# A change to a kernel

A Trainium2 kernel in raw Bass. Each change is traced through the code before it is run; then its result is given, and at the end why.

## The inputs

From the reference program:

~~~python
D_MODEL = 2048
BATCH = 1
SEQ = 256
DEPTH = 1
DEC_BATCH = 8
DEC_SEQ = 8
PAST_LEN = 256
PAGE_SIZE = 128
HEAD_DIM = 128
N_HEADS = 8
N_KV = 2
HPG = N_HEADS // N_KV
ATTN_DIM = N_HEADS * HEAD_DIM
KV_DIM = N_KV * HEAD_DIM
MIX_DIM = D_MODEL
CONV_DIM = MIX_DIM - ATTN_DIM
CONV_WIDTH = 3
CMP_BLOCK = 32
CMP_STRIDE = 16
CMP_HID = 2 * HEAD_DIM
SEL_BLOCK = 64
TOP_N = 8
WINDOW = 512
Q_BLOCK = 64
N_BUCKETS = 32
MAX_DIST = 128
N_KEYS = 128
N_EXPERTS = N_KEYS * N_KEYS
PEER_HEADS = 8
PEER_TOPK = 16
PEER_DK = 256
PEER_CHUNK = 128
PLE_DIM = 256
N_SLOTS = 4
N_BRANCH = 3
IN_COLS = ATTN_DIM + 6 * KV_DIM + N_BRANCH * N_HEADS + 3 * CONV_DIM
SPLITS = [ATTN_DIM, ATTN_DIM + 6 * KV_DIM, ATTN_DIM + 6 * KV_DIM + N_BRANCH * N_HEADS]
EPS = 1e-6
NEG = -1e30
FORCE = 1e4
kernel_name = "hybrid_nsa_shortconv_peer_step"
~~~

The reference program's inputs, by name, type and shape:

~~~text
x_prompt: float32 [1, 256, 2048]
x_sample: float32 [8, 8, 2048]
p_prompt: float32 [1, 1, 256, 256]
p_sample: float32 [1, 8, 8, 256]
cache_kv: float32 [1, 20, 128, 4, 2, 128]
state_win: float32 [1, 8, 256, 2, 2, 128]
state_conv: float32 [1, 8, 2, 1024]
page_table: int32 [8, 2]
rel_bias: float32 [32, 8]
norm1: float32 [1, 2048]
w_in: float32 [1, 2048, 5656]
qk_gain: float32 [1, 4, 128]
cmp_pe: float32 [1, 2, 32, 128]
cmp_w1: float32 [1, 2, 4096, 256]
cmp_w2: float32 [1, 2, 256, 128]
conv_w: float32 [1, 3, 1024]
conv_b: float32 [1, 1024]
out_gain: float32 [1, 2048]
w_out: float32 [1, 2048, 2048]
norm2: float32 [1, 2048]
peer_wq: float32 [1, 2048, 2048]
peer_keys: float32 [1, 2, 128, 128]
peer_u: float32 [1, 16384, 2048]
peer_v: float32 [1, 16384, 2048]
norm3: float32 [1, 2048]
ple_gate: float32 [1, 2048, 2048]
ple_proj: float32 [1, 256, 2048]
~~~

## The kernel

This version passes the check below. Parts that the changes do not touch are left out, as marked.

~~~python
import math
from contextlib import ExitStack
import numpy as np
import concourse.bass as bass
from concourse import mybir
D = 2048
KC = D // 128
NP, NB, NT = 256, 8, 8
PAST, PAGE = 256, 128
HD, NH, NG = 128, 8, 2
HPG = NH // NG
ATT = NH * HD
# ... lines 13 to 16 left out
BLK, STRIDE, HID = 32, 16, 256
# ... lines 18 to 20 left out
PLE = 256
EPS, NEG = 1e-6, -1e30
ROWS = (128, 128, NB * NT)
SUBS, SSTEP = 10, 8
STEPS = SUBS * SSTEP
EARLY = 4 * SSTEP
TOK = sum(ROWS)
# ... lines 28 to 37 left out
NCST = C_OH + NBIAS
def shape_constants():
# ... lines 40 to 53 left out
    nf = np.maximum(n, 1).astype(np.float32)
    large = exact + (np.log(nf / np.float32(exact)) / np.float32(math.log(MAXDIST / exact))
                     * np.float32(NBUCKET - exact)).astype(np.int32)
    bucket = np.where(n < exact, n, np.minimum(large, NBUCKET - 1))
    bucket = np.where(dist >= 0, bucket, NBUCKET)
    c[bucket, C_OH + np.arange(NBIAS)] = 1.0
    return c
IN_COLS = [512 * i for i in range(5)] + [QKV + GATES + 512 * i for i in range(6)]
# ... lines 62 to 67 stand in the diff
    a["w_in"], a["w_in_gates"] = column_blocks(w, IN_COLS), column_blocks(w, [QKV], GATES)
# ... lines 69 to 74 stand in the diff
    fp32, i32, u32 = mybir.dt.float32, mybir.dt.int32, mybir.dt.uint32
    ALU, ACT, AX = mybir.AluOpType, mybir.ActivationFunctionType, mybir.AxisListType
# ... lines 77 to 79 left out
    bank = [ctx.enter_context(nc.psum_tensor(f"bank{i}", [128, 512], fp32)) for i in range(8)]
    n_dram = nc.dram_tensor("n_rows", (TOK, D), fp32, kind="Internal").ap()
    xn_dram = nc.dram_tensor("xn_rows", (128, KC * 192), fp32, kind="Internal").ap()
    tab_dram = nc.dram_tensor("bias_table", (NH, NBIAS), fp32, kind="Internal").ap()
    bias_dram = nc.dram_tensor("bias_rows", (128, NH, NBIAS), fp32, kind="Internal").ap()
    def sem(name):
        return ctx.enter_context(nc.semaphore(name))
    def buf(off, *dims):
        n = math.prod(dims)
        assert off + n <= PITCH
        a = arena[:, off:off + n]
        if len(dims) == 1:
            return a
        names = "abcde"[:len(dims)]
        return a.rearrange(f"p ({' '.join(names)}) -> p {' '.join(names)}",
                           **{x: d for x, d in zip(names[1:], dims[1:])})
    def rep(ap, *dims):
        return bass.AP(ap.tensor, ap.offset, [list(ap.ap[0])] + [list(d) for d in dims])
    T0 = 0
    W0 = T0 + KC * 384
    Z0 = W0 + 4 * 8 * 512
    ZC0 = Z0 + 3 * 2560
    X0 = ZC0 + 9 * 1024
    K0 = X0 + 3 * 1024
    xT = buf(T0, KC, 384)
# ... lines 105 to 111 stand in the diff
    att = buf(X0, 3, 1024)
# ... lines 113 to 119 stand in the diff
    bias_s = buf(K0 + NCST + 648, DMAX + 1)
    bias_p = buf(K0 + NCST + 912, NH, 256)
    g2 = [buf(X0 + 1024, D), buf(K0 + NCST + 912, D)]
    cw = buf(K0 + NCST + 912 + 2048, 4, CONV)
    S0 = K0 + NCST + 912 + 2048 + 4096
    stats = buf(S0, 256)
    tab = buf(S0 + 256, NH)
    bias_row = buf(S0 + 264, NBIAS)
    g24 = buf(S0 + 264, 4, 3, NH)
# ... lines 129 to 156 left out
    P0 = K0 + NCST + 2960
# ... lines 158 to 165 left out
    u_ext = buf(Z0 + 6656, 4, 210)
    sq_q = buf(Z0 + 6656, 4, 192)
    sq_c = buf(Z0 + 2048, 8, 192)
    u_rows = buf(ZC0, 512)
    def h_hold(j, x):
        return (buf(Z0 + 3584, 4, 192)[:, x, 0:128], buf(Z0 + 3584, 4, 192)[:, x, 128:192]) if j else (conv_P(4 + x), conv_S(4 + x))
    x_root = buf(S0 + 1240, 192)
    hist = buf(S0 + 1432, 8, 18)
    cwT = buf(S0 + 1576, 4, 8)
# ... lines 175 to 181 stand in the diff
    fv = buf(P0 + 640, 2, PK)
    fi = buf(P0 + 672, 2, PK)
    fh = buf(P0 + 704, 2, PK)
    fl = buf(P0 + 736, 2, PK)
    e0 = buf(P0 + 768, 2, PK)
# ... lines 187 to 193 stand in the diff
    score = [buf(o, 512) for o in (ZC0, ZC0 + 512)] + [buf(X0 + o, 512) for o in (0, 512)] + \
            [buf(X0 + 512 * i, 512) for i in range(6)]
    n_rep = [buf(ZC0 + 3072, D), buf(ZC0 + 5120, D)]
    acc = buf(ZC0 + 7168, D)
    staged = acc[96:128, :]
    n_src = [None, buf(K0 + NCST + 912, D), buf(T0, D)]
    u_row = [buf(W0 + j * D, D) for j in range(4)]
    v_row = [buf(W0 + (4 + j) * D, D) for j in range(4)]
    ple_w = [buf(ZC0 + 1024 * i, 2, 512) for i in range(2)]
    sig = buf(K0 + NCST + 912, 2, 512)
    hT = buf(T0, KC, 256)
    hT_s = buf(ZC0 + 2048, KC, 64)
    gate_w = [buf(o, 2, 512) for o in (T0 + 4096, T0 + 5120, X0, X0 + 1024, X0 + 2048,
                                         ZC0 + 5120, ZC0 + 6144, Z0 + 6144)]
# ... lines 208 to 214 stand in the diff
    w_used, mm_done, mm_ev = map(sem, ("w_used", "mm_done", "mm_ev"))
    u_ready, shift_a, out_done = map(sem, ("u_ready", "shift_a", "out_done"))
    qkv_ready, vn_in = sem("qkv_ready"), sem("vn_in")
    w1_in, w2_in, pe_in_s, conv_done, u_out = [sem("w1_in0"), sem("w1_in1")], sem("w2_in"), sem("pe_in"), sem("conv_done"), sem("u_out")
    page_s = [sem(f"page_in{b}") for b in range(NB // 2)]
    cmp_mm, hid_ready, kc_mm, kc_ready, kcT_mm, cmp_done = map(sem, (
        "cmp_mm", "hid_ready", "kc_mm", "kc_ready", "kcT_mm", "cmp_done"))
    s_mm, biased, exp_done, p_scaled, pt_mm, pt_ev, o_mm, o_ev = map(sem, (
        "s_mm", "biased", "exp_done", "p_scaled", "pt_mm", "pt_ev", "o_mm", "o_ev"))
    past_k, past_v, kv_out, vp_in, sk_mm, sk_ev = map(sem, ("past_k", "past_v", "kv_out", "vp_in", "sk_mm", "sk_ev"))
    bt_mm, bt_ev, rb_used, hb_ev, qTb_done = map(sem, ("bt_mm", "bt_ev", "rb_used", "hb_ev", "qTb_done"))
# ... lines 226 to 228 left out
    chan_in, hist_mm, hist_ev, xn_ready, xn_out, xnT_in = map(sem, (
        "chan_in", "hist_mm", "hist_ev", "xn_ready", "xn_out", "xnT_in"))
    rc_in = [sem(f"rc_in{j}") for j in range(3)]
    rc_used, cz_ev, ch_ev, cv_done, ut_mm, ut_ev = map(sem, ("rc_used", "cz_ev", "ch_ev", "cv_done", "ut_mm", "ut_ev"))
    sqc_ready, sums_mm, roots_set, roots_mm, scaled = map(sem, ("sqc_ready", "sums_mm", "roots_set", "roots_mm", "scaled"))
    attT_mm, attT_ev = sem("attT_mm"), sem("attT_ev")
    g2_in, n1_ready, n2_ready = sem("g2_in"), sem("n1_ready"), sem("n2_ready")
    h_ev, oc_mm, turn_mm, turn_ev = sem("h_ev"), sem("oc_mm"), sem("turn_mm"), sem("turn_ev")
    sqo_ready, osum_mm = sem("sqo_ready"), sem("osum_mm")
    h_ready = sem("h_ready")
    keys_s, keys_mm, keys_ev, sc_mm, sc_ev, qT_done = map(sem, ("keys_in", "keys_mm", "keys_ev", "sc_mm", "sc_ev", "qT_done"))
# ... lines 240 to 243 left out
    n_out = sem("n_out")
    rep_in, stage_in, rep_act, rep_dve = map(sem, ("rep_in", "stage_in", "rep_act", "rep_dve"))
# ... lines 246 to 255 stand in the diff
    TBLOCKS = [HD * i for i in range(NH)] + [1536, 1664, 2048, 2176]
    LAST = 8 * SSTEP
# ... lines 258 to 304 left out
    xp = I["x_prompt"][0].rearrange("(t p) d -> t p d", p=128)
    xs = I["x_sample"].rearrange("b t d -> (b t) d")
    cache = I["cache_kv"][0].rearrange("n p s g d -> n p (s g d)")
    swin = I["state_win"][0].rearrange("b (a p) s g d -> b p a (s g d)", p=128)
    swin_ba = I["state_win"][0].rearrange("b (a p) s g d -> p (b a) (s g d)", p=128)
    kv_p = O[2][0].rearrange("b (t p) s g d -> (b t) p (s g d)", p=128)
    win_p = O[3][0].rearrange("b (t p) s g d -> (b t) p (s g d)", p=128)
    kv_s = O[5][0].rearrange("b t s g d -> (b t) (s g d)")
    win_s = O[6][0].rearrange("b t s g d -> b t (s g d)")
# ... lines 314 to 325 stand in the diff
        def fill_z(blk):
            c0, n = w_in_cols[blk], GATES if blk == 10 else 512
# ... lines 328 to 340 stand in the diff
        sp.dma_start(cw[:, 0:3, :], bass.AP(I["conv_w"].tensor, 0, [[0, 128], [CONV, 3], [1, CONV]])).then_inc(cw_in, 16)
        sp.dma_start(cw[:, 3, :], bass.AP(I["conv_b"].tensor, 0, [[0, 128], [1, CONV]])).then_inc(cw_in, 16)
        sp.wait_ge(bias_hop, 16)
        sp.wait_ge(n1_ready, 1)
# ... lines 345 to 351 left out
        for blk in range(6, 9):
            fill_z(blk)
        sp.wait_ge(u_ready, 1)
        for d, dst in ((1, sh1), (2, sh2)):
            sp.dma_start(dst[d:128, 0, :], cu[0:128 - d, 0, :]).then_inc(shift_a, 16)
        fill_z(9)
        sp.dma_start(state_rows[0:2 * NB, :], I["state_conv"][0].rearrange("b w c -> (b w) c")).then_inc(chan_in, 16)
# ... lines 359 to 361 left out
        for r in range(2 * NH):
            sp.dma_start(bias_s[NT * r:NT * r + NT, :],
                         bass.AP(bt, (r % NH) * NBIAS + DMAX - PAST, [[NH * NBIAS - 1, NT], [1, DMAX + 1]])).then_inc(bias_in, 16)
        for blk in range(10, 12):
# ... lines 366 to 376 left out
        def compress_weights(kind, part):
            rows = slice(0, W1_CUT) if part == 0 else slice(W1_CUT, BLK)
# ... lines 379 to 382 left out
        for b in range(NB):
# ... lines 384 to 386 left out
        for kind in range(2):
            sp.dma_start(pe_in[kind][0:BLK, :], I["cmp_pe"][0, kind]).then_inc(pe_in_s, 16)
        compress_weights(0, 1)
# ... lines 390 to 396 stand in the diff
        compress_weights(1, 1)
        sp.wait_ge(qkv_ready, 1)
# ... lines 399 to 402 left out
        for b in range(NB):
            sp.dma_start(win_s[b, PAST - NT:PAST, :], z[b * NT:b * NT + NT, 2, 2048:2560]).then_inc(kv_out, 16)
# ... lines 405 to 418 stand in the diff
                sp.dma_start(v_prompt[:, t, w, :], z[:, t, c0:c0 + 256]).then_inc(vp_in, 16)
        sp.wait_ge(vp_in, 64)
        sp.dma_start(h[:, 0, :], xp[0]).then_inc(x_in, 16)
# ... lines 422 to 429 left out
        def rows_out(t):
            sp.dma_start(n_dram[128 * t:128 * t + ROWS[t], :], n_tok[t][0:ROWS[t], :]).then_inc(n_out, 16)
# ... lines 432 to 450 left out
        def past_load(s, kv):
            dst, done = ((past_keys, past_k), (past_vals, past_v))[kv]
# ... lines 453 to 489 left out
        sp.dma_start(h[:, 1, :], xp[1]).then_inc(x_in, 16)
        sp.dma_start(h[0:64, 2, :], xs).then_inc(x_in, 16)
# ... lines 492 to 499 stand in the diff
        for f in range(2, 19):
            fill_b(f)
# ... lines 502 to 509 left out
        def ple_load(n):
            if n >= 2:
                sp.wait_ge(ple_used, n - 1 if n < 4 else 6)
            sp.dma_start(ple_w[n % 2], I["ple_proj"][n % 4]).then_inc(ple_in[n % 2], 16)
        sp.wait_ge(sc_mm, SUBS)
        sp.dma_start(n_src[2][0:64, :], n_dram[256:TOK, :]).then_inc(src_in[2], 16)
# ... lines 516 to 520 left out
        def y_out(b):
            sp.wait_ge(y_ready, b + 1)
# ... lines 523 to 525 left out
        for q in range(32):
            blk, part = divmod(q, 8)
            if GW <= q < 29:
                sp.wait_ge(gw_used, q - GW + 1)
# ... lines 530 to 550 left out
        for i in range(4):
            sp.wait_ge(y_ready, 4 + i + 1)
# ... lines 553 to 555 left out
        sp.wait_ge(kv_out, 16 * (5 + NB))
        sp.wait_ge(out_done, 16 * (1 + 12))
    @block.gpsimd
    def _(pool):
        for k in range(STEPS):
# ... lines 561 to 565 left out
            for j in range(4):
                if k:
                    pool.wait_ge(u_used, 4 * (k - 1) + j + 1)
                pool.indirect_dma_start(u_row[j], None, I["peer_u"][0],
                                        bass.IndirectOffsetOnAxis(idx[:, i, c + j:c + j + 1], 0)).then_inc(u_in[j], 16)
            for j in range(4):
                if k:
                    pool.wait_ge(v_used, 4 * (k - 1) + j + 1)
                pool.indirect_dma_start(v_row[j], None, I["peer_v"][0],
# ... lines 575 to 586 stand in the diff
        def root(src, dst):
            roots[0] += 1
            act.wait_ge(v_ready, roots[0])
            act.activation(dst, src, ACT.Sqrt).then_inc(root_ready, 1)
        tcount = [0]
        def odd_transposes(n, put):
            for c in range(1, n, 2):
                act.wait_ge(t_mm, tcount[0] + c + 1)
# ... lines 595 to 601 stand in the diff
            if wait <= 8:
                act.activation(dst(0, slice(0, 512)), bank[3 * (n % 2)][:, :], ACT.Copy, scale=stats[:, 3:4]).then_inc(mm_ev, 1)
                return
            for t in range(2):
                act.activation(dst(t, slice(0, 512)), bank[3 * (n % 2) + t][:, :], ACT.Copy, scale=stats[:, 3 + t:4 + t])
            for side in range(2):
                rows = slice(64 * side, 64 * side + 64)
                ins = act.activation(dst(2, slice(256 * side, 256 * side + 256)), bank[3 * (n % 2) + 2][rows, 0:256], ACT.Copy,
                                     scale=stats[rows, 5:6])
# ... lines 611 to 617 stand in the diff
            z_out(blk, 6 + blk + 1, lambda t, c: z[0:ROWS[t], t, 512 * blk + c.start:512 * blk + c.stop])
        act.wait_ge(hist_mm, 1)
# ... lines 620 to 623 left out
        for t in range(3):
            ins = act.activation(gate[0:ROWS[t], t, :], bank[t][0:ROWS[t], 0:GATES], ACT.Sigmoid,
                                 scale=stats[0:ROWS[t], 3 + t:4 + t])
        ins.then_inc(mm_ev, 1)
        z_out(11, 12, lambda t, c: z[0:ROWS[t], t, 2048 + c.start:2048 + c.stop])
        def raw_out(kind):
            for c in range(1, NB + 2, 2):
                act.wait_ge(t_mm, tcount[0] + c + 1)
# ... lines 632 to 638 left out
                ins.then_inc(t_ev[1], 1)
# ... lines 640 to 704 left out
            if u > 1:
                prompt_o(u - 2)
# ... lines 707 to 728 stand in the diff
                act.activation(score[i], bank_of(i)[:, :], ACT.Copy, scale=stats[:, 250 + i:251 + i] if i < 4 else 1.0)\
                   .then_inc(sc_ev, 1)
# ... lines 731 to 756 left out
        def channels_b(dst, n, first, gain):
            for c in range(n):
                act.wait_ge(bt_mm, first + c // 2 + 1)
                ins = act.activation(dst[:, c, :], bank[4 + (c // 2) % 4][:, 192 * (c % 2):192 * (c % 2) + 192], ACT.Copy,
                                     scale=gT[:, 3, c:c + 1] if gain else 1.0)
# ... lines 762 to 770 left out
        def before_gelu(k):
# ... lines 772 to 788 left out
            if k == 22:
                root(stats[:, 137:139], stats[:, 140:142])
                channels_b(nT_b, KC, 4, False)
        def behind_gelu(k):
# ... lines 793 to 795 left out
                act.activation(half_out[0:64, blk % 2, :], bank[5 + 2 * (blk % 2)][64:128, 0:256], ACT.Copy).then_inc(half_ev, 1)
            if 23 <= k < 27:
# ... lines 798 to 808 stand in the diff
                act.wait_ge(rep_dve, i - 1)
# ... lines 810 to 824 left out
        def gate_sigmoid(b):
            act.wait_ge(gate_mm, b + 1)
            if b:
                act.wait_ge(y_ready, b)
            for t in range(2):
                ins = act.activation(sig[:, t, :], bank[4 + t][:, :], ACT.Sigmoid, scale=stats[:, 147 + t:148 + t])
            ins.then_inc(sig_ready, 1)
# ... lines 832 to 900 left out
        for k in range(STEPS):
# ... lines 902 to 907 left out
            if i in (2, 3):
                act.wait_ge(hT_mm, i - 1)
                for j in range(4):
                    c = 8 * (i - 2) + 4 + j
                    ins = act.activation(hT[:, c, :], bank[6 + j // 2][:, 256 * (j % 2):256 * (j % 2) + 256], ACT.Copy,
                                         scale=gT[:, 2, c:c + 1])
                ins.then_inc(hT_ev, 1)
# ... lines 915 to 942 left out
        for blk in range(4):
            act.wait_ge(mm_done, N_GATE + blk + 1)
            if blk >= 2:
                act.wait_ge(y_ready, 4 + blk - 1)
# ... lines 947 to 949 left out
            act.activation(sig[0:64, blk % 2, 256:512], sig[0:64, blk % 2, 256:512], ACT.Sigmoid, scale=stats[0:64, 149:150])\
               .then_inc(sig_ready, 1)
    @block.vector
    def _(dve):
        steps = [0]
        def step(ins):
            steps[0] += 1
            ins.then_inc(dve_step, 1)
            dve.wait_ge(dve_step, steps[0])
        roots = [0]
        def inv_rms(ss, v, y, t, width):
            step(dve.tensor_scalar(v, ss, 1.0 / width, EPS, ALU.mult, ALU.add))
            dve.sem_inc(v_ready, 1)
            roots[0] += 1
            dve.wait_ge(root_ready, roots[0])
            step(dve.reciprocal(y, y))
            step(dve.tensor_tensor(t, y, y, ALU.mult))
            step(dve.tensor_tensor(t, t, v, ALU.mult))
            step(dve.tensor_scalar(t, t, -0.5, 1.5, ALU.mult, ALU.add))
            step(dve.tensor_tensor(y, y, t, ALU.mult))
        tcount = [0]
        evens, odds = [0], [0]
        def even_transposes(n, put):
            evens[0] += (n + 1) // 2
            odds[0] += n // 2
            for c in range(0, n, 2):
                dve.wait_ge(t_mm, tcount[0] + c + 1)
                put(dve, c).then_inc(t_ev[0], 1)
            tcount[0] += n
        def squares(src, junk, acc):
            return dve.tensor_tensor_reduce(out=junk, in0=src, in1=src, scale=1.0, scalar=0.0,
# ... lines 981 to 1012 stand in the diff
                               (g, g, a, ALU.mult)):
            step(dve.tensor_tensor(out, x, y, alu))
        step(squares(g, a, stats[:, 123:124]))
        dve.sem_inc(conv_done, 1)
# ... lines 1017 to 1019 left out
        for half in range(2):
            ins = dve.tensor_tensor(xn_half[half], xT[:, 8 * half:8 * half + 8, 128:TOK], rep(x_root, [0, 8], [1, 192]), ALU.mult)
# ... lines 1022 to 1050 left out
        dve.sem_inc(qkv_ready, 1)
# ... lines 1052 to 1071 left out
        dve.sem_inc(hn_ready, 1)
# ... lines 1073 to 1075 left out
        dve.sem_inc(cmp_done, 1)
        step(dve.tensor_reduce(gs, g24, AX.X, ALU.add))
        def bias_max(u, par, parts):
# ... lines 1079 to 1084 left out
            dve.sem_inc(biased, 1)
        def weigh(u, par, parts, gates_, mask):
# ... lines 1087 to 1094 left out
            dve.sem_inc(p_scaled, 1)
# ... lines 1096 to 1107 left out
        def head_squares(u):
# ... lines 1109 to 1113 left out
            dve.tensor_scalar(xT_a[:, u, :], o, gT[:, 3, u:u + 1], None, ALU.mult).then_inc(sqo_ready, 1)
        dve.wait_ge(bias_in, 17 * 16)
        dve.wait_ge(vp_in, 64)
        for u in range(NH + 1):
            if u < NH:
                if u >= 3:
                    dve.wait_ge(pt_mm, u - 2)
# ... lines 1121 to 1127 stand in the diff
                prompt_weigh(u - 1)
            if u > 1:
# ... lines 1130 to 1155 left out
        def second_norm(tiles):
# ... lines 1157 to 1167 left out
            dve.sem_inc(n2_ready, 1)
# ... lines 1169 to 1172 left out
        inv_rms(stats[:, 120:121], stats[:, 120:121], stats[:, 126:127], stats[:, 160:161], ATT)
        dve.wait_ge(x_in, 64)
        for blk in range(4):
# ... lines 1176 to 1179 left out
            dve.scalar_tensor_tensor(out=v, in0=bank[4 + blk][:, :], scalar=stats[:, 126:127], in1=v,
                                     op0=ALU.mult, op1=ALU.add).then_inc(h_ev, 1)
# ... lines 1182 to 1188 stand in the diff
        second_norm((0,))
        def item(k):
# ... lines 1191 to 1210 left out
            if 18 <= k < 22:
                blk = k - 18
                if blk == 0:
                    dve.wait_ge(x_in, 96)
# ... lines 1215 to 1248 left out
        def pick(i, part):
# ... lines 1250 to 1252 left out
            if part == 0:
                dve.wait_ge(sc_ev, i + 1)
# ... lines 1255 to 1272 left out
            elif part == 5:
# ... lines 1274 to 1280 left out
                dve.sem_inc(e_in, 1)
# ... lines 1282 to 1288 left out
            else:
                step(dve.scalar_tensor_tensor(out=e0, in0=e0, scalar=float(NKEY), in1=e1, op0=ALU.mult, op1=ALU.add))
                step(dve.tensor_copy(idx[:, i, :], e0.rearrange("p a b -> p (a b)")))
                dve.sem_inc(idx_ready, 1)
# ... lines 1293 to 1319 left out
        def spread_staged(i):
# ... lines 1321 to 1324 left out
            dve.sem_inc(rep_dve, 1)
        def add_peer(i):
# ... lines 1327 to 1330 left out
            dve.sem_inc(h_seen, 1)
# ... lines 1332 to 1335 left out
        def prompt_y(b):
            dve.wait_ge(sig_ready, b + 1)
# ... lines 1338 to 1344 left out
            dve.sem_inc(y_ready, 1)
        def hT_out(rnd):
            dve.wait_ge(hT_mm, rnd + 1)
# ... lines 1348 to 1351 left out
            ins.then_inc(hT_ev, 1)
        def head_norm():
# ... lines 1354 to 1358 left out
            dve.sem_inc(roots_set, 1)
        def scale_heads(r):
# ... lines 1361 to 1367 left out
            dve.sem_inc(scaled, 1)
        def late_conv(j):
# ... lines 1370 to 1382 left out
            dve.sem_inc(ch_ev, 1)
# ... lines 1384 to 1398 left out
            dve.sem_inc(cv_done, 1)
        def conv_norm():
# ... lines 1401 to 1404 left out
            dve.sem_inc(roots_set, 1)
        def scale_conv():
# ... lines 1407 to 1411 left out
            dve.sem_inc(scaled, 1)
# ... lines 1413 to 1437 left out
        def last_turned(q):
            dve.wait_ge(hT_mm, 2 + q + 1)
            dve.tensor_tensor(hT_s[:, 4 * q:4 * q + 4, :], bank[6 + q % 2][:, 0:256].rearrange("p (c t) -> p c t", c=4),
                              rep(gT[:, 2, 4 * q:4 * q + 1], [1, 4], [0, 64]), ALU.mult).then_inc(hT_ev, 1)
        for q in range(4):
            dve.wait_ge(acc_ev, SUBS + q)
# ... lines 1444 to 1448 left out
        dve.wait_ge(h_seen, SUBS + 3)
        step(squares(h[0:64, 2, :], acc[0:64, :], stats[0:64, 146:147]))
        inv_rms(stats[:, 146:147], stats[:, 146:147], stats[:, 149:150], stats[:, 160:161], D)
        dve.sem_inc(h_ready, 1)
        for blk in range(4):
            dve.wait_ge(sig_ready, 4 + blk + 1)
# ... lines 1455 to 1458 left out
            dve.sem_inc(y_ready, 1)
    @block.tensor
    def _(pe):
        pe.sem_inc(w_used, 4)
        runs = [0]
        evs = [0, 0]
        def transposes(n, src_of):
            for c in range(n):
                par = c % 2
                if evs[par] >= 1:
                    pe.wait_ge(t_ev[par], evs[par])
                for dst, src, rows in src_of(c):
                    ins = pe.transpose(bank[6 + par][0:src.shape[1], dst:dst + rows], src, ident[0:rows, 0:rows])
                ins.then_inc(t_mm, 1)
# ... lines 1473 to 1488 stand in the diff
            for half in range(2):
                slot = (2 * par + half) % 4
                pe.wait_ge(w_in[slot], f)
                for t in range(tiles):
                    for k in range(8):
                        ins = pe.matmul(bank[3 * par + t][0:ROWS[t], 0:width], xT[:, 8 * half + k, 128 * t:128 * t + ROWS[t]],
# ... lines 1495 to 1502 left out
        def blocks(first, count, tiles):
            with pe.Fori(0, count // 2) as i:
                for par in range(2):
                    product(i * 2 + (first + par + 1), i * 16 + (8 * first + 16), par, tiles)
                    pe.wait_ge(w_used, i * 4 + (4 + 2 * (first + par + 1)))
                    pe.sem_inc(mm_done, 1)
        def root_rows(out, n, col_P, col_S):
            pe.matmul(out[:, n:n + 128], rep(stats[:, col_P:col_P + 1], [0, 128]), ident, start=True, stop=True)
# ... lines 1511 to 1528 stand in the diff
            pe.transpose(bank[6][:, 32 * c:32 * c + 32], cu[96:128, 0, 128 * c:128 * c + 128], ident[96:128, 96:128])
            pe.transpose(bank[7][:, 256 + 16 * c:272 + 16 * c], state_rows[0:16, 128 * c:128 * c + 128], ident[0:16, 0:16])
        root_rows(bank[7], 0, 4, 5).then_inc(hist_mm, 1)
        for n in (10, 11):
            product(n + 1, 16 * (n // 2) + 16, n % 2, 3 if n == 10 else 2, GATES if n == 10 else 512)
            pe.wait_ge(w_used, 4 + 2 * (n + 1))
            pe.sem_inc(mm_done, 1)
# ... lines 1536 to 1547 left out
        def first_layer(kind):
            pe.wait_ge(t_ev[0], evs[0])
            pe.wait_ge(t_ev[1], evs[1])
# ... lines 1551 to 1605 left out
        def turn_probs(u):
# ... lines 1607 to 1620 left out
            pe.transpose(ob[0:ncmp, 128:256], pb[u % 3][:, 512:512 + ncmp], ident).then_inc(pt_mm, 1)
# ... lines 1622 to 1643 left out
        for c in range(8):
            ins = pe.transpose(bank[6 + c // 4][:, 128 * (c % 4):128 * (c % 4) + 128], bg[:, 0, 128 * c:128 * c + 128], ident)
            if c % 4 == 3:
                ins.then_inc(turn_mm, 1)
# ... lines 1648 to 1654 left out
        def out_part(n, part):
# ... lines 1656 to 1661 left out
            if part == 0:
                pe.wait_ge(w_used, 4 + 2 * n + 1)
                pe.sem_inc(oc_mm, 1)
            else:
                pe.wait_ge(w_used, 4 + 2 * (n + 1))
                pe.sem_inc(mm_done, 1)
        def h_turn(blk):
# ... lines 1669 to 1671 left out
            ins.then_inc(turn_mm, 1)
# ... lines 1673 to 1686 left out
        for blk in range(1, 4):
            for part in range(2):
                out_part(N_OUT + blk, part)
            h_turn(blk - 1)
        pe.wait_ge(h_ev, 4)
# ... lines 1692 to 1708 stand in the diff
            n = N_WQ + blk
            pe.wait_ge(w_used, 4 + 2 * (n + 1))
            pe.sem_inc(mm_done, 1)
        pe.wait_ge(qT_done, 4)
        pe.wait_ge(n2_ready, 1)
        for i in range(4):
            for e in range(4):
                ins = pe.matmul(bank[4][32 * e:32 * e + 32, i:i + 1], ident[:, 32 * i:32 * i + 32], stats[:, 139:140],
                                start=True, stop=True)
        ins.then_inc(keys_mm, 1)
        def key_scores(out, qT, i, c0):
            for half in range(2):
                for hp in range(2):
                    for e in range(4):
# ... lines 1723 to 1728 stand in the diff
        def sample_scores(s):
            pe.wait_ge(past_k, 80 * (s + 1))
# ... lines 1731 to 1756 left out
        def sample_values(s):
# ... lines 1758 to 1768 left out
            pe.transpose(bank[7][0:NWIN, 256:384], p[:, 528:528 + NWIN], ident).then_inc(pt_mm, 1)
# ... lines 1770 to 1840 left out
        def item(k):
# ... lines 1842 to 1864 left out
            if k == 27:
                pe.wait_ge(qTb_done, 4)
                for i in range(4, SUBS):
                    if i >= 8:
                        pe.wait_ge(sc_ev, i - 3)
# ... lines 1870 to 1930 left out
        for k in range(EARLY):
# ... lines 1932 to 1951 left out
            for v in items[0 if k == 16 else 1:]:
# ... lines 1953 to 1966 stand in the diff
                pe.wait_ge(ple_in[slot], 16 * 3)
            for c in range(2):
                ins = pe.matmul(bank[PLE_BANK[i]][0:64, :], pleT[:, c, 256:TOK], ple_w[slot][:, c, :],
                                start=(c == 0), stop=(c == 1))
            ins.then_inc(ple_used, 1)
        def prompt_gate(q):
            blk, part = divmod(q, 8)
            if part == 0:
                if blk == 0:
                    pe.wait_ge(hT_ev, 4)
                else:
                    pe.wait_ge(y_ready, blk)
# ... lines 1979 to 1992 left out
            ins.then_inc(gw_used, 1)
# ... lines 1994 to 2000 stand in the diff
                sample_ple(2)
# ... lines 2002 to 2006 left out
            if i in (1, 2):
                pe.wait_ge(h_seen, 8)
                if i == 2:
                    pe.wait_ge(hT_ev, 2)
# ... lines 2011 to 2015 left out
                ins.then_inc(hT_mm, 1)
# ... lines 2017 to 2024 left out
        def last_turn(q):
            pe.wait_ge(h_seen, SUBS + q)
            if q >= 2:
                pe.wait_ge(hT_ev, 4 + q - 1)
# ... lines 2029 to 2031 left out
            ins.then_inc(hT_mm, 1)
        def first_gate(q):
            pe.wait_ge(hT_ev, 4 + q + 1)
# ... lines 2035 to 2037 left out
        pe.wait_ge(y_ready, 4)
# ... lines 2039 to 2045 left out
        ins = first_gate(3)
        ins.then_inc(gw_used, 1)
        pe.wait_ge(gw_used, 33)
        pe.sem_inc(mm_done, 1)
        for i in range(1, 4):
            n = N_GATE + i - 1
            if i >= 2:
                pe.wait_ge(sig_ready, 4 + i - 1)
# ... lines 2054 to 2060 left out
            pe.sem_inc(mm_done, 1)
# ... lines 2062 to 2071 left out
    arrays, ins = {}, {}
    for name, a in laid_out(inputs).items():
        arrays[f"in_{name}"] = a
        ins[name] = nc.dram_tensor(f"in_{name}", a.shape, mybir.dt.from_np(a.dtype), kind="ExternalInput").ap()
# ... lines 2076 to 2079 left out
~~~

## The check

Each version is built for the chip and then run in the instruction-level simulator with its race detector on. The run must end, and the outputs must be finite and agree with the reference within bounds. A version can fail by a data race, a semaphore race, a deadlock, NaN or inf, wrong values, a read of memory that it has not written, or a refusal by the build. The simulator fills memory that was never written with NaN and refuses most reads of bytes that still belong to an earlier tile.

## Change 1, to the kernel above

~~~diff
--- before.py
+++ after.py
@@ -62,6 +62,8 @@
 WIDE_COLS = [512 * i for i in range(4)]
 def column_blocks(w, cols, n=512):
     return np.ascontiguousarray(np.stack([w[:, c:c + n].reshape(-1, 128, n).transpose(1, 0, 2) for c in cols]))
+def channel_major(rows):
+    return np.ascontiguousarray(rows.reshape(rows.shape[0], -1, 128).transpose(2, 1, 0))
 def laid_out(inputs):
     a = {name: np.ascontiguousarray(inputs[name]) for name in _INS}
     w = a.pop("w_in")[0]
@@ -69,6 +71,13 @@
     for name in ("w_out", "peer_wq", "ple_gate", "ple_proj"):
         a[name] = column_blocks(a[name][0], WIDE_COLS)
     a["cmp_w1"] = np.ascontiguousarray(a["cmp_w1"][0].reshape(2, BLK, HD, HID).transpose(0, 2, 1, 3))
+    x = np.concatenate([a["x_prompt"][0], a["x_sample"].reshape(NB * NT, D)])
+    a["x_cols0"] = channel_major(x[0:128])
+    a["x_cols1"] = channel_major(x[128:TOK])
+    a["p_cols"] = channel_major(np.concatenate([a.pop("p_prompt")[0, 0], a.pop("p_sample")[0].reshape(NB * NT, PLE)]))
+    a["key_cols"] = np.ascontiguousarray(a.pop("peer_keys")[0].transpose(2, 0, 1))
+    by_channel = [a.pop("norm1"), a["norm2"], a.pop("norm3"), a.pop("out_gain"), *a["conv_w"][0], a["conv_b"], a["qk_gain"][0, 0:1]]
+    a["gain_cols"] = np.ascontiguousarray(np.concatenate([g.reshape(-1, 128).T for g in by_channel], axis=1))
     a["cst"] = shape_constants()
     return a
 def build(nc, I, O):
@@ -105,7 +114,7 @@
     ring = [buf(W0 + s * 4096, 8, 512) for s in range(4)]
     z = buf(Z0, 3, 2560)
     h = buf(Z0, 3, D)
-    junk = buf(Z0 + 3 * D, 3, D)
+    junk = [buf(Z0 + 3 * D, D), buf(X0, D), buf(X0, D)]
     n_tok = [buf(Z0 + D, D), buf(T0, D), buf(T0 + D, D)]
     bg, cu, sh1 = (buf(ZC0 + i * 3072, 3, 1024) for i in range(3))
     sh2 = buf(X0, 3, 1024)
@@ -113,7 +122,6 @@
     cst = buf(K0, NCST)
     ident = cst[:, C_ID:C_ID + 128]
     gT = buf(K0 + NCST, 4, KC)
-    gain_rows = buf(X0 + 1024, 128)
     bias_rep = [buf(ZC0 + 1024, NH // 2, NBIAS), buf(ZC0 + 4096, NH // 2, NBIAS)]
     qg = buf(K0 + NCST + 64, 4, HD)
     gate = buf(K0 + NCST + 576, 3, GATES)
@@ -175,7 +183,6 @@
     qg_T = buf(S0 + 1608, 1)
     ones = buf(S0 + 1609, 1)
     ring_b = [buf(o, 4, 512) for o in (T0 + 4096, ZC0 + 5120, X0 + 1024, K0 + NCST + 912)]
-    keys_in = buf(P0, 2, 128)
     keysT = buf(P0 + 256, 2, 128)
     sv = buf(P0 + 512, 4, PK)
     si = buf(P0 + 576, 4, PK)
@@ -187,7 +194,6 @@
     e1 = buf(P0 + 800, 2, PK)
     wgt = buf(P0 + 832, SUBS, 32)
     idx = buf(P0 + 1152, SUBS, 32).bitcast(i32)
-    p_in = buf(P0 + 1472, 3, PLE)
     pleT = buf(P0 + 2240, 2, TOK)
     cand = buf(P0 + 2880, 2, PK, PK)
     cut = buf(P0 + 3392, 512)
@@ -208,7 +214,7 @@
     GW = 5
     x_in, cst_in, small_in, first_in, cw_in, dve_step, hn_ready = map(sem, ("x_in", "cst_in", "small_in", "first_in", "cw_in", "dve_step", "hn_ready"))
     v_ready, root_ready = sem("v_ready"), sem("root_ready")
-    x0_in, gains_in = sem("x0_in"), sem("gains_in")
+    x0_in, gains_in, xT0_in, xT1_in, xT1_ready = sem("x0_in"), sem("gains_in"), sem("xT0_in"), sem("xT1_in"), sem("xT1_ready")
     t_mm, t_ev = sem("t_mm"), [sem("t_ev_bank6"), sem("t_ev_bank7")]
     bias_mm, bias_sb, bias_hop, bias_in = map(sem, ("bias_mm", "bias_sb", "bias_hop", "bias_in"))
     w_in = [sem(f"w_in{s}") for s in range(4)]
@@ -246,10 +252,10 @@
     src_in = [None, sem("src_in1"), sem("src_in2")]
     gelu_done, weighed, diag_ready, acc_ev = map(sem, ("gelu_done", "weighed", "diag_ready", "acc_ev"))
     ple_in, ple_used = [sem("ple_in0"), sem("ple_in1")], sem("ple_used")
-    pleT_mm, pleT_ev, sig_ready, y_ready = map(sem, ("pleT_mm", "pleT_ev", "sig_ready", "y_ready"))
+    sig_ready, y_ready = sem("sig_ready"), sem("y_ready")
     h_seen = sem("h_seen")
     gw_in = [sem(f"gate_w_in{j}") for j in range(len(gate_w))]
-    gw_used, p_in_s, hT_mm, hT_ev, gate_mm = map(sem, ("gate_w_used", "p_in", "hT_mm", "hT_ev", "gate_mm"))
+    gw_used, pleT_in, hT_mm, hT_ev, gate_mm = map(sem, ("gate_w_used", "pleT_in", "hT_mm", "hT_ev", "gate_mm"))
     N_OUT, N_WQ, N_GATE = 12, 16, 20
     W1_CUT = (8192 - 5120) // HID
     w_in_cols = [QKV + GATES + 512 * i for i in range(6)] + [512 * i for i in range(4)] + [QKV, 2048]
@@ -314,12 +320,8 @@
     block = ctx.enter_context(nc.Block())
     @block.sync
     def _(sp):
-        def tiles_of(src_p, src_s, dst, s):
-            for t in range(2):
-                sp.dma_start(dst[:, t, :], src_p[t]).then_inc(s, 16)
-            sp.dma_start(dst[0:64, 2, :], src_s).then_inc(s, 16)
-        sp.dma_start(cst, I["cst"]).then_inc(cst_in, 16)
-        sp.dma_start(h[:, 0, :], xp[0]).then_inc(x0_in, 16)
+        sp.dma_start(gT.rearrange("p i k -> p (i k)"), I["gain_cols"][:, 0:4 * KC]).then_inc(gains_in, 16)
+        sp.dma_start(xT[:, :, 0:128], I["x_cols0"]).then_inc(xT0_in, 16)
         def fill(f, src, n=512):
             sp.wait_ge(w_used, f + 1)
             sp.dma_start(ring[f % 4][:, :, 0:n], src).then_inc(w_in[f % 4], 16)
@@ -328,13 +330,17 @@
             for half in range(2):
                 fill(2 * blk + half, w_piece("in", c0, 8 * half, 8), n)
         fill_z(0)
+        sp.dma_start(h[:, 0, :], xp[0]).then_inc(x0_in, 16)
         fill_z(1)
+        sp.dma_start(buf(S0 + 1576, 33), I["gain_cols"][:, 4 * KC:4 * KC + 33]).then_inc(cw_in, 16)
+        sp.dma_start(cst, I["cst"]).then_inc(cst_in, 16)
         sp.dma_start(h[:, 1, :], xp[1]).then_inc(x_in, 16)
         sp.dma_start(h[0:64, 2, :], xs).then_inc(x_in, 16)
         sp.dma_start(h[64:128, 2, :], xs).then_inc(x_in, 16)
         sp.dma_start(pages[0:1, :], I["page_table"].rearrange("(o b) n -> o (b n)", o=1)).then_inc(small_in, 16)
         sp.dma_start(qg, bass.AP(I["qk_gain"].tensor, 0, [[0, 128], [HD, 4], [1, HD]])).then_inc(small_in, 16)
         fill_z(2)
+        sp.dma_start(xT[:, :, 128:TOK], I["x_cols1"]).then_inc(xT1_in, 16)
         sp.wait_ge(bias_sb, 1)
         sp.dma_start(tab_dram, bias_row[0:NH, :]).then_inc(bias_hop, 16)
         fill_z(3)
@@ -390,7 +396,7 @@
         for kind in range(2):
             sp.dma_start(w2[kind], I["cmp_w2"][0, kind].rearrange("(a p) h -> p a h", p=128)).then_inc(w2_in, 16)
         for b in range(NB):
-            sp.wait_ge(t_mm, KC + 1 + b + 1)
+            sp.wait_ge(t_mm, 1 + b + 1)
             page_rows(1, b)
         sp.wait_ge(cmp_mm, 2)
         compress_weights(1, 0)
@@ -405,14 +411,14 @@
         sp.dma_start(win_s[:, 0:PAST - NT, :], I["state_win"][0].rearrange("b t s g d -> b t (s g d)")[:, NT:, :])\
           .then_inc(out_done, 16)
         sp.dma_start(g2[0], bass.AP(I["norm2"].tensor, 0, [[0, 128], [1, D]])).then_inc(g2_in, 16)
-        sp.dma_start(keys_in, I["peer_keys"][0].rearrange("a n k -> n a k")).then_inc(keys_s, 16)
+        sp.dma_start(keysT, I["key_cols"]).then_inc(keys_s, 16)
         def fill_rows(n, half, name):
             blk = (n - N_OUT) % 4
             part = 1 - half if name == "out" else half
             fill(2 * n + half, w_piece(name, 512 * blk, 8 * part, 8))
-        sp.wait_ge(t_mm, KC + 2 * (NB + 2))
+        sp.wait_ge(t_mm, 2 * (NB + 2))
         fill_rows(N_OUT, 0, "out")
-        sp.wait_ge(t_mm, KC + 2 * (NB + 2) + 12)
+        sp.wait_ge(t_mm, 2 * (NB + 2) + 12)
         sp.wait_ge(kv_out, 16 * (5 + NB))
         for t in range(2):
             for w, c0 in enumerate((1792, 2304)):
@@ -492,8 +498,7 @@
         fill_b(0)
         fill_b(1)
         sp.wait_ge(attT_mm, 2)
-        tiles_of(I["p_prompt"][0, 0].rearrange("(t p) d -> t p d", p=128),
-                 I["p_sample"][0].rearrange("b t d -> (b t) d"), p_in, p_in_s)
+        sp.dma_start(pleT, I["p_cols"]).then_inc(pleT_in, 16)
         sp.wait_ge(hn_ready, 2)
         sp.dma_start(g2[1], bass.AP(I["norm2"].tensor, 0, [[0, 128], [1, D]])).then_inc(g2_in, 16)
         sp.wait_ge(bt_mm, 4)
@@ -575,12 +580,6 @@
                                         bass.IndirectOffsetOnAxis(idx[:, i, c + j:c + j + 1], 0)).then_inc(v_in[j], 16)
     @block.scalar
     def _(act):
-        for i, name in enumerate(("norm1", "norm2", "norm3", "out_gain")):
-            act.dma_start(gain_rows[KC * i:KC * i + KC, :], I[name][0].rearrange("(k p) -> k p", p=128)).then_inc(gains_in, 16)
-        for w in range(3):
-            act.dma_start(gain_rows[64 + 8 * w:72 + 8 * w, :], I["conv_w"][0, w].rearrange("(c p) -> c p", p=128)).then_inc(gains_in, 16)
-        act.dma_start(gain_rows[88:96, :], I["conv_b"][0].rearrange("(c p) -> c p", p=128)).then_inc(gains_in, 16)
-        act.dma_start(gain_rows[96:97, :], I["qk_gain"][0, 0:1, :]).then_inc(gains_in, 16)
         act.dma_start(tab[0:NBUCKET, :], I["rel_bias"]).then_inc(first_in, 16)
         act.sem_inc(mm_ev, 2)
         roots = [0]
@@ -595,7 +594,7 @@
                 put(act, c).then_inc(t_ev[1], 1)
             tcount[0] += n
         act.wait_ge(turn_ev, 1)
-        root(stats[:, 0:3], stats[:, 3:6])
+        root(stats[:, 0:1], stats[:, 3:4])
         act.wait_ge(n1_ready, 1)
         def z_out(n, wait, dst):
             act.wait_ge(mm_done, wait)
@@ -611,7 +610,8 @@
             ins.then_inc(mm_ev, 1)
         for part, region in enumerate((bg, cu, sh1)):
             if part == 1:
-                odd_transposes(KC, lambda e, c: e.activation(xT[:, c, 128:TOK], bank[7][:, 128:TOK], ACT.Copy, scale=gT[:, 0, c:c + 1]))
+                root(stats[:, 1:3], stats[:, 4:6])
+                act.wait_ge(n1_ready, 2)
             for j in range(2):
                 z_out(j, 2 * part + j + 1, lambda t, c: region[0:ROWS[t], t, 512 * j + c.start:512 * j + c.stop])
         for blk in range(4):
@@ -707,22 +707,20 @@
         prompt_o(NH - 1)
         root(stats[:, 120:121], stats[:, 126:127])
         for blk in range(3):
-            act.wait_ge(turn_mm, 7 + blk + 1)
+            act.wait_ge(turn_mm, 2 + blk + 1)
             for c in range(4 * blk, 4 * blk + 4):
                 ins = act.activation(nT_a[:, c, :], bank[blk][:, 128 * (c % 4):128 * (c % 4) + 128], ACT.Copy,
                                      scale=gT[:, 1, c:c + 1])
             ins.then_inc(turn_ev, 1)
         root(stats[:, 136:137], stats[:, 139:140])
-        act.wait_ge(keys_mm, 1)
-        act.activation(keysT, bank[1][:, 0:256].rearrange("p (a b) -> p a b", a=2), ACT.Copy).then_inc(keys_ev, 1)
         for blk in range(4):
             act.wait_ge(mm_done, N_WQ + blk + 1)
             for sub in range(4):
                 ins = act.activation(qT_a[:, 4 * blk + sub, :], bank[4 * ((blk + 1) % 2) + sub][:, 0:128], ACT.Copy)
             ins.then_inc(qT_done, 1)
-        act.wait_ge(keys_mm, 2)
+        act.wait_ge(keys_mm, 1)
         act.activation(stats[:, 250:254], bank[4][:, 0:4], ACT.Copy).then_inc(keys_ev, 1)
-        act.wait_ge(keys_ev, 2)
+        act.wait_ge(keys_ev, 1)
         def scores_out(first, last, bank_of):
             for i in range(first, last):
                 act.wait_ge(sc_mm, i + 1)
@@ -798,11 +796,6 @@
                 queries_b(k - 23)
             if k == 27:
                 scores_out(4, SUBS, lambda i: bank[4 + i % 4])
-            if k == 33:
-                act.wait_ge(pleT_mm, 1)
-                for c in range(2):
-                    ins = act.activation(pleT[:, c, :], bank[4 + c][:, 0:TOK], ACT.Copy)
-                ins.then_inc(pleT_ev, 1)
         def stage_rows(i):
             if i >= 2:
                 act.wait_ge(rep_act, i - 1)
@@ -981,32 +974,36 @@
                                             op0=ALU.mult, op1=ALU.add, accum_out=acc)
         step(dve.memset(stats, 1.0))
         step(dve.memset(tab[NBUCKET:NBUCKET + 1, :], NEG))
-        dve.wait_ge(turn_mm, 1)
-        dve.tensor_copy(buf(S0 + 1576, 33), bank[1][:, 4 * KC:4 * KC + 33])
-        step(dve.tensor_copy(gT.rearrange("p i k -> p (i k)"), bank[1][:, 0:4 * KC]))
+        dve.wait_ge(gains_in, 16)
         dve.sem_inc(turn_ev, 1)
+        dve.wait_ge(xT0_in, 16)
         for c in range(0, KC, 4):
-            dve.wait_ge(turn_mm, c // 4 + 2)
-            dve.tensor_tensor(xT[:, c:c + 4, 0:128], bank[4 + c // 4][:, :].rearrange("p (c t) -> p c t", c=4),
+            dve.tensor_tensor(xT[:, c:c + 4, 0:128], xT[:, c:c + 4, 0:128],
                               rep(gT[:, 0, c:c + 1], [1, 4], [0, 128]), ALU.mult).then_inc(turn_ev, 1)
         dve.wait_ge(x0_in, 16)
-        for t in range(3):
-            if t == 1:
-                dve.wait_ge(x_in, 48)
-            ins = squares(h[:, t, :], junk[:, t, :], stats[:, t:t + 1])
-        step(ins)
-        inv_rms(stats[:, 0:3], stats[:, 0:3], stats[:, 3:6], stats[:, 6:9], D)
+        step(squares(h[:, 0, :], junk[0], stats[:, 0:1]))
+        inv_rms(stats[:, 0:1], stats[:, 0:1], stats[:, 3:4], stats[:, 6:7], D)
+        dve.sem_inc(n1_ready, 1)
+        dve.wait_ge(x_in, 48)
+        for t in (1, 2):
+            step(squares(h[:, t, :], junk[t], stats[:, t:t + 1]))
+        inv_rms(stats[:, 1:3], stats[:, 1:3], stats[:, 4:6], stats[:, 7:9], D)
         dve.sem_inc(n1_ready, 1)
         dve.wait_ge(bias_mm, 1)
         dve.tensor_copy(bias_row[0:NH, :], bank[2][0:NH, 0:NBIAS]).then_inc(bias_sb, 1)
-        even_transposes(KC, lambda e, c: e.tensor_scalar(xT[:, c, 128:TOK], bank[6][:, 128:TOK], gT[:, 0, c:c + 1], None, ALU.mult))
+        dve.wait_ge(xT1_in, 16)
+        for c in range(0, KC, 4):
+            ins = dve.tensor_tensor(xT[:, c:c + 4, 128:TOK], xT[:, c:c + 4, 128:TOK],
+                                    rep(gT[:, 0, c:c + 1], [1, 4], [0, 192]), ALU.mult)
+        step(ins)
+        dve.sem_inc(xT1_ready, 1)
         dve.wait_ge(mm_ev, 2 + 6)
         step(dve.tensor_tensor(cu[:, 0, :], cu[:, 0, :], sh1[:, 0, :], ALU.mult))
         dve.memset(sh2[0:2, 0, :], 0.0)
         step(dve.memset(sh1[0:1, 0, :], 0.0))
         dve.sem_inc(u_ready, 1)
         dve.wait_ge(shift_a, 2 * 16)
-        dve.wait_ge(cw_in, 32)
+        dve.wait_ge(cw_in, 48)
         a, b, c, g = sh1[:, 0, :], sh2[:, 0, :], cu[:, 0, :], bg[:, 0, :]
         for out, x, y, alu in ((a, a, cw[:, 1, :], ALU.mult), (b, b, cw[:, 0, :], ALU.mult), (a, a, b, ALU.add),
                                (b, c, cw[:, 2, :], ALU.mult), (a, a, b, ALU.add), (a, a, cw[:, 3, :], ALU.add),
@@ -1121,7 +1118,7 @@
                 bias_max(u, u % 2, prompt_parts(u))
             if u == 1:
                 for c in (0, 4):
-                    dve.wait_ge(turn_mm, c // 4 + 6)
+                    dve.wait_ge(turn_mm, c // 4 + 1)
                     dve.tensor_tensor(xT_a[:, 8 + c:12 + c, :], bank[6 + c // 4][:, :].rearrange("p (c t) -> p c t", c=4),
                                       rep(gT[:, 3, 8 + c:9 + c], [1, 4], [0, 128]), ALU.mult).then_inc(turn_ev, 1)
             if u:
@@ -1182,7 +1179,7 @@
             dve.wait_ge(h_ev, blk + 1)
             if blk < 3:
                 step(out_squares(0, blk))
-        dve.wait_ge(turn_mm, 11)
+        dve.wait_ge(turn_mm, 6)
         dve.tensor_tensor(nT_a[:, 12:16, :], bank[3][:, :].rearrange("p (c t) -> p c t", c=4),
                           rep(gT[:, 1, 12:13], [1, 4], [0, 128]), ALU.mult).then_inc(turn_ev, 1)
         step(out_squares(0, 3))
@@ -1473,16 +1470,6 @@
                 evs[par] += 1
         def tok_tiles(src, tiles=(0, 1, 2)):
             return lambda c: [(128 * t, src(t, c)[0:ROWS[t], :], ROWS[t]) for t in tiles]
-        def x_tile(t, c):
-            return h[:, t, 128 * c:128 * c + 128]
-        pe.wait_ge(cst_in, 16)
-        pe.wait_ge(gains_in, 16 * 9)
-        pe.transpose(bank[1][:, 0:97], gain_rows[0:97, :], ident[0:97, 0:97]).then_inc(turn_mm, 1)
-        pe.wait_ge(x0_in, 16)
-        for c in range(KC):
-            ins = pe.transpose(bank[4 + c // 4][:, 128 * (c % 4):128 * (c % 4) + 128], x_tile(0, c), ident)
-            if c % 4 == 3:
-                ins.then_inc(turn_mm, 1)
         pe.wait_ge(turn_ev, 5)
         def product(done, f, par, tiles, width=512):
             pe.wait_ge(mm_ev, done)
@@ -1511,18 +1498,16 @@
             return pe.matmul(out[:, n + 128:n + 192], rep(stats[0:64, col_S:col_S + 1], [0, 128]), ident[0:64, 0:64],
                              start=True, stop=True)
         blocks(0, 2, 1)
+        pe.wait_ge(cst_in, 16)
         pe.wait_ge(first_in, 16)
         pe.wait_ge(dve_step, 2)
         pe.matmul(bank[2][0:NH, 0:NBIAS], tab[0:NBUCKET + 1, :], cst[0:NBUCKET + 1, C_OH:C_OH + NBIAS],
                   start=True, stop=True).then_inc(bias_mm, 1)
-        pe.wait_ge(x_in, 48)
-        transposes(KC, tok_tiles(x_tile, (1, 2)))
         blocks(2, 6, 1)
-        pe.wait_ge(t_ev[0], 8)
-        pe.wait_ge(t_ev[1], 8)
+        pe.wait_ge(xT1_ready, 1)
         pe.wait_ge(bias_sb, 1)
         blocks(8, 2, 2)
-        pe.wait_ge(n1_ready, 1)
+        pe.wait_ge(n1_ready, 2)
         pe.wait_ge(u_ready, 1)
         pe.wait_ge(chan_in, 16)
         for c in range(8):
@@ -1692,17 +1677,11 @@
         pe.wait_ge(turn_ev, 9)
         query_part(0, 0)
         h_turn(3)
-        pe.wait_ge(keys_s, 16)
-        for a in range(2):
-            ins = pe.transpose(bank[1][:, 128 * a:128 * a + 128], keys_in[:, a, :], ident)
-        ins.then_inc(keys_mm, 1)
         pe.wait_ge(turn_ev, 11)
         query_part(0, 1)
         for blk in range(4):
             if blk:
-                if blk == 1:
-                    pe.wait_ge(keys_ev, 1)
-                else:
+                if blk > 1:
                     pe.wait_ge(qT_done, blk - 1)
                 query_part(blk, 0)
                 query_part(blk, 1)
@@ -1723,6 +1702,7 @@
                         ins = pe.matmul(out[32 * e:32 * e + 32, 128 * (2 * hp + half):128 * (2 * hp + half) + 128],
                                         qT[:, 4 * e + 2 * hp + half, c0:c0 + 32], keysT[:, half, :], start=True, stop=True)
             ins.then_inc(sc_mm, 1)
+        pe.wait_ge(keys_s, 16)
         for i in range(4):
             key_scores(bank[i], qT_a, i, 32 * i)
         pe.wait_ge(sc_ev, 4)
@@ -1953,14 +1933,6 @@
                 item(v)
         for k in range(EARLY, LAST):
             weighted_rows(k)
-            if k == 33:
-                pe.wait_ge(p_in_s, 48)
-                pe.wait_ge(sc_ev, SUBS)
-                for c in range(2):
-                    for t in range(3):
-                        ins = pe.transpose(bank[4 + c][:, 128 * t:128 * t + ROWS[t]], p_in[0:ROWS[t], t, 128 * c:128 * c + 128],
-                                           ident[0:ROWS[t], 0:ROWS[t]])
-                ins.then_inc(pleT_mm, 1)
         def sample_ple(i):
             slot = LAST_COLS[i] % 2
             if i >= 2:
@@ -1994,7 +1966,8 @@
             if part == 7:
                 pe.wait_ge(gw_used, q + 1)
                 pe.sem_inc(gate_mm, 1)
-        pe.wait_ge(pleT_ev, 1)
+        pe.wait_ge(pleT_in, 16)
+        pe.wait_ge(sc_ev, SUBS)
         for i in range(2 * SSTEP):
             if i == 2 * SSTEP - 1:
                 pe.wait_ge(sig_ready, 4)
~~~

### Trace

1. The hunks in order.
- `channel_major`, `laid_out`: new arrays `x_cols0`, `x_cols1`, `p_cols`, `key_cols`, `gain_cols`; several names popped.
- `junk` becomes three buffers; `gain_rows`, `keys_in`, `p_in` go.
- Semaphores: `xT0_in`, `xT1_in`, `xT1_ready`, `pleT_in` added; `pleT_mm`, `pleT_ev`, `p_in` removed.
- SP: gains and x columns loaded first; `cst` and `h` later; `cw_in` gets a third DMA; `t_mm` constants lose `KC`; `keysT` and `pleT` filled by DMA.
- ACT: gain DMAs, odd x transposes, key and `pleT` copies go; a second `root` appears.
- DVE: in-place scaling of `xT`; norm split into tile 0 and tiles 1, 2; `cw_in` wait 48; `turn_mm` waits lowered by 5.
- PE: x, gain, key and p transposes go; waits on `cst_in`, `xT1_ready`, `n1_ready` 2, `keys_s`, `pleT_in`.

2. Host layouts. `channel_major` of 128 rows reshapes to (128,16,128) and transposes to [p, k, t], so `xT[p,k,t]` = x[t, 128k+p], as the old transposes gave. `x` has 256+64 = 320 rows, so `x_cols1` is [128,16,192] and fits `xT[:, :, 128:TOK]`. `p_cols` is [128,2,320], the shape of `pleT`. `key_cols` is (k, a, n), the transpose of the old `n a k` tile. `gain_cols` has 16·4 + 8·3 + 8 + 1 = 97 columns in the old row order; columns 64 to 96 are the 33 at `S0 + 1576`, holding `cwT` (32) and `qg_T` (1). Values agree.

3. Do popped names have readers left? Printed reads of `norm2`, `conv_w`, `conv_b` and `qk_gain` keep their entries. The printed readers of `norm1`, `norm3`, `out_gain`, `peer_keys`, `p_prompt` and `p_sample` are all removed. Reads in left-out lines cannot be judged.

4. Start of DVE. `gains_in` has one DMA and the wait is 16, its full count. `turn_ev` becomes 1, then `xT0_in` 16, then c = 0, 4, 8, 12 raise `turn_ev` to 5. PE waits for 5 before any product, so it reads scaled columns. In-place `tensor_tensor` has identical input and output patterns, and both inputs start at partition 0, so the quadrant hazard in the Trainium skill's VectorE page does not arise. ACT reads `gT` only after `turn_ev` 1, itself behind `gains_in`.

5. Does the split norm deadlock? DVE: sum for tile 0, `v_ready` 1, ACT `root` 1, `n1_ready` 1. ACT then runs z_out(0) and z_out(1), which need `mm_done` 1 and 2. PE products 0 and 1 need `mm_ev` 1 and 2, given by `act.sem_inc(mm_ev, 2)`, and fills f = 0..3, which need `w_used` 1..4, given by the initial increment of 4. ACT next takes `root` 2 on `v_ready` 2. DVE gets there after `x_in` 48, three DMAs that SP issues before `fill_z(2)`. SP blocks on `bias_sb` before `fill_z(3)`; that needs `bias_mm`, which PE issues after `blocks(0, 2, 1)`, and DVE past `n1_ready` 2. PE's bias matmul needs `cst_in`, `first_in` and `dve_step` 2, none behind that SP wait. No cycle.

6. Middle and end of that phase. Products 2 to 7 use only columns 0:128. SP reaches `sp.wait_ge(u_ready, 1)` after blocks 6 to 8 are filled; f = 17 needs `w_used` 18, which product 6 supplies. `u_ready` needs `mm_ev` 8, six evacuations. DVE waits for `xT1_in` before that, and its DMA was issued after `fill_z(2)`. PE's `xT1_ready` comes from DVE without needing product 8. The chain runs through.

7. Is the weaker `n1_ready` 1 safe for SP, which waits on it before left-out lines? The old junk ran from ZC0-1536 to ZC0+4608 and crossed `bias_rep` at ZC0+1024. The new `junk[0]` runs Z0+6144 to Z0+8192, which is ZC0-1536 to ZC0+512. It clears `bias_rep` and touches only `bg[:, 0, 0:512]`, which ACT writes after `n1_ready` 1. If the SP lines fill `bias_rep`, they meet no junk.

8. `junk[1]` and `junk[2]` share X0..X0+2048. Each `squares` is wrapped in `step`, so the second write follows a wait. The next printed user is `sh2`: the memset is DVE's own, and the shift DMAs follow `u_ready`, later on DVE. Does ACT overwrite `h` through `z` while tiles 1 and 2 are being squared? `act.wait_ge(n1_ready, 2)` stands before part 1, and `z` is written after all parts. Closed.

9. Statistics columns. The second root writes columns 4:6; ACT reads 3 for tile-0 outputs and 4, 5 only after `n1_ready` 2. PE's `root_rows(bank[7], 0, 4, 5)` follows its own wait for 2. The number of roots rises by one on both engines.

10. Late gains. Three DMAs share `cw_in`, so a wait for the total is sound; 48 is the total. Intermediate counts are unreliable by the Trainium skill's DMA page, and no printed wait uses one. `cst` on PE first serves the bias matmul, behind `cst_in`; DVE follows through `bias_mm`.

11. Counters. PE loses 16 `t_mm`, and ACT and DVE lose their 16 in `tcount`, 8 per parity; SP's printed constants lose `KC` = 16. `turn_mm` loses 1+4 = 5: 6 to 1, 7 to 2, 11 to 6. `turn_ev` keeps its first 5. Does the first later `transposes` call, now with `evs` 0, overwrite history in banks 6 and 7? The old wait there was `t_ev` 8, already met before the history transposes, so it never guarded that read; the guard would lie in left-out lines 1536 to 1547, untouched.

12. Bank 1 in the query phase. Blocks 1 and 3 write banks 0 to 3, where the h turns stood. Removing the `keys_ev` wait leaves `pe.wait_ge(turn_ev, 11)`: 5 + 2 + 3 + 1 = 11, so all four banks have been copied out. `keys_mm` now reaches 1 at bank 4, after `qT_done` 4; ACT's waits are 1 and 1.

13. `keysT` and `pleT`. PE waits `keys_s` 16 before the first score and `pleT_in` 16 before the sample loop. `pe.wait_ge(sc_ev, SUBS)` is kept for banks 4 to 7. The writes now come earlier than before. P0 equals `cw`'s offset (K0+NCST+2960), so `keysT` at P0+256..512 overlays `cw[:, 0, 256:512]`, last read by the prompt convolution; old `keys_in` at P0 overlaid the same row at the same time and order. `pleT` is P0+2240..2880; printed neighbours `idx` end at 1472 and `cand` starts at 2880. Other users of these bytes between the old and new times would be in left-out lines 129 to 165, which are not decided here.

14. Forecast. No printed line gives a cycle, a wrong count or a value difference. The riskiest new access is the early DMA into `keysT` and `pleT`; `pe.wait_ge(keys_s, 16)` and `pe.wait_ge(pleT_in, 16)` close the reads, and the printed layout shows no live tile under the writes. A pass is expected, with a data race through an unseen overlay as the main remaining risk.

Verdict before the run: it passes the check (chance of passing: 75 in 100).

### Result

The version passed the check. It also gave the right result on a Trainium2 chip.

## Why change 1 passed

A near version failed with a semaphore race:

~~~text
SemaphoreRace: SP (I-63) increments semaphore 110:gains_in from 16 to 32 and is not ordered after DVE (I-5017)'s wait for it >= 16, which can be met by SP (I-52) (incremented it to 16) and also by this update: on hardware the wait may pass after either.
~~~

From that version to this one:

~~~diff
--- before.py
+++ after.py
@@ -333,5 +333,5 @@
         sp.dma_start(h[:, 0, :], xp[0]).then_inc(x0_in, 16)
         fill_z(1)
-        sp.dma_start(buf(S0 + 1576, 33), I["gain_cols"][:, 4 * KC:4 * KC + 33]).then_inc(gains_in, 16)
+        sp.dma_start(buf(S0 + 1576, 33), I["gain_cols"][:, 4 * KC:4 * KC + 33]).then_inc(cw_in, 16)
         sp.dma_start(cst, I["cst"]).then_inc(cst_in, 16)
         sp.dma_start(h[:, 1, :], xp[1]).then_inc(x_in, 16)
@@ -1004,5 +1004,5 @@
         dve.sem_inc(u_ready, 1)
         dve.wait_ge(shift_a, 2 * 16)
-        dve.wait_ge(cw_in, 32)
+        dve.wait_ge(cw_in, 48)
         a, b, c, g = sh1[:, 0, :], sh2[:, 0, :], cu[:, 0, :], bg[:, 0, :]
         for out, x, y, alu in ((a, a, cw[:, 1, :], ALU.mult), (b, b, cw[:, 0, :], ALU.mult), (a, a, b, ALU.add),
~~~

The place most easily broken is the split of the gain load. `gain_cols` reaches the arena in two SP DMAs: columns 0 to 63 go to `gT`, and columns 64 to 96 to `buf(S0 + 1576, 33)`. DVE needs only the first before it scales `xT`, so it waits with `dve.wait_ge(gains_in, 16)`.

That wait is sound because one DMA alone increments `gains_in`. The second DMA signals `cw_in`, which two `cw` DMAs also use. DVE waits for all three at once with `dve.wait_ge(cw_in, 48)`, and no other printed wait uses `cw_in`.

The near version put the second DMA on `gains_in`. Its message names SP I-63 raising the semaphore from 16 to 32, SP I-52 raising it to 16, and DVE I-5017 waiting for 16. In the printed code only two DMAs increment `gains_in` in that version, and SP issues them in this order, so I-52 is the `gT` DMA and I-63 the 33-column DMA. Nothing makes SP issue the second only after DVE has passed its wait or after the first has landed.

The rule is the message's: a wait must not be one that a later update, ordered neither after the wait nor after the updates it counted, could also meet. The Trainium skill's DMA page gives the mechanism: two DMAs in flight on one semaphore can fill a partial count before the first has landed. DVE could then scale with incomplete `gT`. The near version on a chip: not run.

The trace in hindsight. Step 4 decided it ("`gains_in` has one DMA and the wait is 16, its full count"), with step 10 for the total of 48: 3 times 16. Recounted and holding: `turn_mm` less 5, `turn_ev` 5+2+3+1 = 11, fill 17 needing `w_used` 18 = 4+14, `junk[0]` ending at ZC0+512.

One phrase is too narrow. Step 7 says that `junk[0]` "touches only `bg[:, 0, 0:512]`", but its part below ZC0 also overlays `z[:, 2, 1024:2560]`. This does no harm, because ACT writes `z` only after all three parts, as step 8 notes.

Steps 3, 7, 11 and 13 leaned on left-out lines: other readers of popped names, the fill of `bias_rep`, the guard on banks 6 and 7, and other tiles over `keysT` and `pleT`. For the simulator, the pass closes these doubts as faults for the inputs run; the chip run shows a right result. Step 14 ranked the `keysT` and `pleT` DMAs as riskiest, while the near version broke at the semaphore of step 4.

To carry over. When one load is split into DMAs that are needed at different times, check that the semaphore of each partial wait is incremented by no other DMA that is ordered neither after the wait nor after the DMAs it counts, and that a semaphore shared by unordered DMAs is waited on only for their full total.
